# A change to a kernel

A Trainium2 kernel in raw Bass. Each change is traced through the code before it is run; then its result is given, and at the end why.

## The inputs

From the reference program:

~~~python
D_MODEL = 1024
BATCH = 1
SEQ = 256
DEPTH = 2
N_MIXERS = 3
BLOCK = 128
RMS_EPS = 1e-6
SWA_HEADS = 16
SWA_KV_HEADS = 2
SWA_HEAD_DIM = 64
SWA_WINDOW = 128
REL_BUCKETS = 32
REL_MAX_DIST = 128
SB_HEADS = 16
SB_HEAD_DIM = 64
MLA_HEADS = 16
MLA_NOPE_DIM = 64
MLA_ROPE_DIM = 32
MLA_V_DIM = 64
MLA_Q_RANK = 384
MLA_KV_RANK = 256
ROPE_THETA = 10000.0
FFN_DIM = 2816
N_EXPERTS = 8
TOP_K = 2
EXPERT_DIM = 3584
kernel_name = 'hybrid_swa_stickbreak_mla_moe_trunk'
_drawn_inputs = setup_inputs
def setup_inputs(seed: int = 0) -> dict:
    key = jax.random.key(seed)
    ks = jax.random.split(key, 24)
    f32 = jnp.float32
    nA, nB, nC = _n_layers_of(0), _n_layers_of(1), _n_layers_of(2)
    n_dense, n_moe = len(range(0, DEPTH, 2)), len(range(1, DEPTH, 2))
    def w(k, shape, fan_in):
        return jax.random.normal(k, shape, f32) * (fan_in ** -0.5)
    def gain(k, shape):
        return 1.0 + 0.02 * jax.random.normal(k, shape, f32)
    qkv_a = (SWA_HEADS + 2 * SWA_KV_HEADS) * SWA_HEAD_DIM
    mla_down = MLA_Q_RANK + MLA_KV_RANK + MLA_ROPE_DIM
    return {
        'x': jax.random.normal(ks[0], (BATCH, SEQ, D_MODEL), f32),
        'rel_bias': 0.5 * jax.random.normal(ks[1], (REL_BUCKETS, SWA_HEADS), f32),
        'attn_norm': gain(ks[2], (DEPTH, D_MODEL)),
        'ffn_norm': gain(ks[3], (DEPTH, D_MODEL)),
        'final_norm': gain(ks[4], (D_MODEL,)),
        'swa_w_qkv': w(ks[5], (nA, D_MODEL, qkv_a), D_MODEL),
        'swa_b_qkv': 0.02 * jax.random.normal(ks[6], (nA, qkv_a), f32),
        'swa_sinks': 0.5 * jax.random.normal(ks[7], (nA, SWA_HEADS), f32),
        'swa_w_o': w(ks[8], (nA, SWA_HEADS * SWA_HEAD_DIM, D_MODEL), SWA_HEADS * SWA_HEAD_DIM),
        'sb_w_qkv': w(ks[9], (nB, D_MODEL, 3 * SB_HEADS * SB_HEAD_DIM), D_MODEL),
        'sb_w_o': w(ks[10], (nB, SB_HEADS * SB_HEAD_DIM, D_MODEL), SB_HEADS * SB_HEAD_DIM),
        'mla_w_down': w(ks[11], (nC, D_MODEL, mla_down), D_MODEL),
        'mla_q_norm': gain(ks[12], (nC, MLA_Q_RANK)),
        'mla_w_uq': w(ks[13], (nC, MLA_Q_RANK, MLA_HEADS * (MLA_NOPE_DIM + MLA_ROPE_DIM)), MLA_Q_RANK),
        'mla_kv_norm': gain(ks[14], (nC, MLA_KV_RANK)),
        'mla_w_ukv': w(ks[15], (nC, MLA_KV_RANK, MLA_HEADS * (MLA_NOPE_DIM + MLA_V_DIM)), MLA_KV_RANK),
        'mla_w_o': w(ks[16], (nC, MLA_HEADS * MLA_V_DIM, D_MODEL), MLA_HEADS * MLA_V_DIM),
        'ffn_w_gate': w(ks[17], (n_dense, D_MODEL, FFN_DIM), D_MODEL),
        'ffn_w_up': w(ks[18], (n_dense, D_MODEL, FFN_DIM), D_MODEL),
        'ffn_w_down': w(ks[19], (n_dense, FFN_DIM, D_MODEL), FFN_DIM),
        'moe_router': w(ks[20], (n_moe, D_MODEL, N_EXPERTS), D_MODEL),
        'moe_w_gate': w(ks[21], (n_moe, N_EXPERTS, D_MODEL, EXPERT_DIM), D_MODEL),
        'moe_w_up': w(ks[22], (n_moe, N_EXPERTS, D_MODEL, EXPERT_DIM), D_MODEL),
        'moe_w_down': w(ks[23], (n_moe, N_EXPERTS, EXPERT_DIM, D_MODEL), EXPERT_DIM),
    }
def setup_inputs(seed=0):
    import zlib
    import numpy as np
    out = dict(_drawn_inputs(seed))
    spreads = {}
    factors = {'final_norm': 2.872, 'swa_sinks': 5.349}
    for name, (base, spread) in spreads.items():
        noise = np.random.default_rng([zlib.crc32(name.encode()), seed]).standard_normal(out[name].shape)
        drawn = base * np.exp(spread * noise) if base else spread * noise
        out[name] = __import__('jax').numpy.asarray(drawn.astype(out[name].dtype))
    for name, factor in factors.items():
        out[name] = (out[name] * factor).astype(out[name].dtype)
    return out
~~~

## The kernel

This version passes the check below. Parts that the changes do not touch are left out, as marked.

~~~python
from contextlib import ExitStack
import numpy as np
import concourse.bass as bass
from concourse import mybir
F32 = mybir.dt.float32
F32R = mybir.dt.float32r
I32 = mybir.dt.int32
ALU = mybir.AluOpType
ACT = mybir.ActivationFunctionType
AX = mybir.AxisListType
P = 128
SEQ, D = 256, 1024
TB = SEQ // P
DT = D // P
HALF = 512
DH = D // HALF
H, HD = 16, 64
FT = H * HD // P
KV = 2
WINDOW = 128
GROUP = 4
BUCKETS, MAX_DIST = 32, 128
FFN = 2816
FFN_TILES = FFN // P
E, EDIM = 8, 3584
BLOCKS = EDIM // HALF
BT = HALF // P
CAP = P
PASSES = -(-SEQ // CAP)
EPS = 1e-6
SCALE = HD ** -0.5
MASKED = -1e30
SOFT_TOP = 30.0
NORM_ORDER = [(tb, dh) for dh in range(DH) for tb in range(TB)]
HALF_T = DT // 2
RAW = 7
SPLIT = 3
FFN_BLOCKS = -(-FFN_TILES // BT)
def block_order(blocks):
    order = []
    for b in range(blocks):
        order += [("gate", b), ("up", b)] + ([("down", b - 1)] if b else [])
    return order + [("down", blocks - 1)]
def unit_ends():
    ends, at = [], {}
    def add(name, *keys):
        at[name] = len(ends)
        ends.extend(keys)
# ... lines 49 to 67 left out
ENDS, AT = unit_ends()
N_MOE = AT["moe"]
MOE_UNITS = len(ENDS) - N_MOE
assert MOE_UNITS % RAW == 0 and MOE_UNITS % SPLIT == 0
COUNTED = np.cumsum([key is None for key in ENDS]).tolist()
MOE_COUNTED = COUNTED[-1] - COUNTED[N_MOE - 1]
def end(name):
    n = AT[name]
    later = [v for v in list(AT.values()) + [len(ENDS)] if v > n]
    return min(later) - 1
C_IDENT, C_TRI, C_BEFORE, C_FLIP, C_IOTA = 0, P, 2 * P, 3 * P, 4 * P
C_DESC = C_IOTA + CAP
C_COLS = C_DESC + E
def constants():
    c = np.zeros((P, C_COLS), np.float32)
    i, j = np.arange(P)[:, None], np.arange(P)[None, :]
    c[:, C_IDENT:C_IDENT + P] = i == j
    c[:, C_TRI:C_TRI + P] = -(i >= j).astype(np.float32)
    c[:, C_BEFORE:C_BEFORE + P] = i < j
    c[:, C_FLIP:C_FLIP + P] = i + j == P - 1
    c[:, C_IOTA:C_IOTA + CAP] = np.arange(CAP)
    c[:, C_DESC:C_DESC + E] = E - np.arange(E)
    return c
def bucket_rows():
    dist = (-np.arange(2 * WINDOW)) % WINDOW
    exact = BUCKETS // 2
    far = np.maximum(dist, 1).astype(np.float32)
    large = exact + (np.log(far / np.float32(exact)) / np.float32(np.log(MAX_DIST / exact))
                     * np.float32(BUCKETS - exact)).astype(np.int32)
    bucket = np.where(dist < exact, dist, np.minimum(large, BUCKETS - 1))
    return (np.arange(BUCKETS)[:, None] == bucket[None, :]).astype(np.float32)
class Uses:
    def __init__(self):
        self.at, self.fills, self.frees, self.next = {}, [0] * 8, [0] * 8, 0
    def use(self, key, bank=None, counted=True):
        if bank is None:
            bank = self.next
            self.next = (bank + 1) % 8
        self.at[key] = (bank, self.fills[bank], self.frees[bank])
        self.fills[bank] += 1
        self.frees[bank] += counted
LAST = H // GROUP - 1
SWA_STEPS = ([("scores", 0), ("scores", 1)]
             + [s for g in range(LAST - 1) for s in
                ([("scores", g + 2), ("transpose", g)] + ([("values", g - 1)] if g else []))]
             + [("transpose", LAST - 1), ("values", LAST - 2), ("project", 0), ("values", LAST - 1),
                ("transpose", LAST), ("project", 1), ("values", LAST)])
def plan():
    u = Uses()
    u.use("bias rows")
    def transposed(name):
        for j in range(4):
            u.use((name, j))
# ... lines 121 to 129 left out
    for step, g in SWA_STEPS:
# ... lines 131 to 137 left out
        elif step == "values":
            u.use(("oT0", g), u.at[("oT0", g - 1)][0] if g == H // GROUP - 1 else None)
        else:
            for tb in range(TB):
# ... lines 142 to 147 left out
    for tb in range(TB):
# ... lines 149 to 165 left out
        for tb in range(TB):
# ... lines 167 to 189 left out
USES, FILLS, FREES = plan()
IN_LOOP = {"g", "u", "y", "gates", "gather", "scatter", "hidT"}
def looped(key):
    return (key if isinstance(key, str) else key[0]) in IN_LOOP
class Steps:
    def __init__(self, engine, sem):
        self.engine, self.sem, self.n, self.i, self.each = engine, sem, 0, None, 0
    def mark(self, instruction):
        instruction.then_inc(self.sem, 1)
        self.n += 1
    def settle(self):
        self.engine.wait_ge(self.sem, self.n if self.i is None else self.i * self.each + self.n)
    def loop(self, i, each):
        self.i, self.each, self.start = i, each, self.n
    def end(self):
        assert self.n - self.start == self.each, (self.n - self.start, self.each)
def build(nc, a):
    ctx = ExitStack()
    with ctx:
        def sb(name, shape, dt=F32):
            return ctx.enter_context(nc.sbuf_tensor(name, shape, dt))
        def sem(name):
            return ctx.enter_context(nc.semaphore(name))
# ... lines 213 to 244 left out
        rstd = sb("rstd", [P, TB])
        peak = sb("peak", [P, 3, TB, GROUP])
        shift = sb("shift", [P, 3, TB, GROUP])
        sink_gap = sb("sink_gap", [P, 3, TB, GROUP])
        sink_exp = sb("sink_exp", [P, 3, TB, GROUP])
        row_sum = sb("row_sum", [P, 3, TB, GROUP])
        total = sb("total", [P, 3, TB, GROUP])
        inverse = sb("inverse", [P, 3, TB, GROUP])
        route = sb("route", [P, 12, TB, E])
        picks = sb("picks", [P, 12, TB])
# ... lines 255 to 262 left out
        before = consts[:, C_BEFORE:C_BEFORE + P]
# ... lines 264 to 270 left out
        bias_rows = work[0:H, H * WINDOW:H * WINDOW + 2 * WINDOW]
        w0 = 3 * P * GROUP
        score = [area.rearrange("p (a k) -> p a k", a=GROUP) for area in
                 (work[:, 0:w0], work[:, w0:2 * w0], h[:, :, :].rearrange("p t d -> p (t d)")[:, 0:w0])]
        probT = work[:, 2 * w0:3 * w0].rearrange("p (a c k) -> p a c k", a=GROUP, c=3)
        probs = work[:, 2 * w0:3 * w0]
        kT = kv_area[:, 0:2048].rearrange("p (t s) -> p t s", t=FT)
# ... lines 278 to 296 left out
        bank = ctx.enter_context(nc.psum_tensor("bank", [P, 8, HALF], F32))
        bias_dram = nc.dram_tensor("bias_dram", [H, 2 * WINDOW], F32)
        raw_full = [sem(f"raw_full{n}") for n in range(RAW)]
        high_done = sem("high_done")
        low_done = sem("low_done")
        units_used = sem("units_used")
        minus_sinks_ready = sem("minus_sinks_ready")
        final_rstd = sem("final_rstd")
        psum_full = [sem(f"psum_full{n}") for n in range(8)]
        psum_free = [sem(f"psum_free{n}") for n in range(8)]
        x_loaded = [sem(f"x_loaded{tb}") for tb in range(TB)]
        consts_loaded = sem("consts_loaded")
        biases_loaded = sem("biases_loaded")
        rel_loaded = sem("rel_loaded")
        small_loaded = sem("small_loaded")
        gain_loaded = sem("gain_loaded")
        input_high_ready = sem("input_high_ready")
        f_high_ready = sem("f_high_ready")
        f_low_ready = sem("f_low_ready")
        gathered_high_ready = sem("gathered_high_ready")
        ones_set = sem("ones_set")
        rows_ready = sem("rows_ready")
        rows_stored = sem("rows_stored")
        hankel_loaded = sem("hankel_loaded")
        bias_ready = sem("bias_ready")
        sumsq_ready = sem("sumsq_ready")
        total_sq_ready = sem("total_sq_ready")
        root_ready = sem("root_ready")
        h_ready = sem("h_ready")
        k_swa_ready = sem("k_swa_ready")
        max_ready = sem("max_ready")
        exp_done = sem("exp_done")
        inverse_ready = sem("inverse_ready")
        probs_ready = sem("probs_ready")
        z_ready = sem("z_ready")
        clamped_ready = sem("clamped_ready")
        soft_ready = sem("soft_ready")
        fail_ready = sem("fail_ready")
        stick_used = sem("stick_used")
        masks_ready = sem("masks_ready")
        gap_ready = sem("gap_ready")
        gap_exp = sem("gap_exp")
        picks_ready = sem("picks_ready")
        items_ready = sem("items_ready")
        place_ready = sem("place_ready")
        gathered_ready = [sem(f"gathered_ready{q}") for q in range(2)]
        weighted_ready = sem("weighted_ready")
        act_steps = sem("act_steps")
        dve_steps = sem("dve_steps")
        trunk_done = sem("trunk_done")
        final_sumsq = sem("final_sumsq")
        eps_set = sem("eps_set")
        final_root = sem("final_root")
        result_ready = sem("result_ready")
        stored = sem("stored")
        def begin(pe, key, i=None):
            b, _, n = USES[key]
            if looped(key):
                pe.wait_ge(psum_free[b], i * FREES[b] + n)
            elif n > 0:
                pe.wait_ge(psum_free[b], n)
            return bank[:, b, :]
        def filled(ins, key):
            ins.then_inc(psum_full[USES[key][0]], 1)
        def full(eng, key, i=None):
            b, n, _ = USES[key]
            eng.wait_ge(psum_full[b], i * FILLS[b] + (n + 1) if looped(key) else n + 1)
            return bank[:, b, :]
        def freed(ins, key):
            ins.then_inc(psum_free[USES[key][0]], 1)
        def taken(eng, key, i=None):
            b, _, n = USES[key]
            eng.wait_ge(psum_free[b], i * FREES[b] + (n + 1) if looped(key) else n + 1)
        def used(eng, n, i=None):
            key = ENDS[n]
            if key is not None:
                full(eng, key, i)
            elif n < N_MOE:
                eng.wait_ge(units_used, COUNTED[n])
            else:
                eng.wait_ge(units_used, i * MOE_COUNTED + COUNTED[n])
        def through(n, i):
            return n + 1 if i is None else i * MOE_UNITS + (n + 1)
        narrow = {n: 2 * KV * HD for n in (AT["qkv0"] + 4, AT["qkv0"] + 5)}
        for kind in ("gate", "up"):
            for n in range(2):
                narrow[AT[("ffn", kind, FFN_BLOCKS - 1)] + n] = FFN - (FFN_BLOCKS - 1) * HALF
        def make_high(act, n, i=None):
            r = n % RAW
            value = 16 * (n // RAW + 1)
            act.wait_ge(raw_full[r], value if i is None else i * (16 * MOE_UNITS // RAW) + value)
            if n >= SPLIT:
                used(act, n - SPLIT, i)
            c = narrow.get(n, HALF)
            nc.scalar.copy(high[n % SPLIT][:, :, 0:c], raw[r][:, :, 0:c]).then_inc(high_done, 1)
        def make_low(dve, n, i=None):
            dve.wait_ge(high_done, through(n, i))
            c = narrow.get(n, HALF)
            nc.vector.tensor_tensor(low[n % SPLIT][:, :, 0:c], raw[n % RAW][:, :, 0:c],
                                    high[n % SPLIT][:, :, 0:c].bitcast(F32), ALU.subtract).then_inc(low_done, 1)
        def hidden(b):
            if b < FFN_BLOCKS - 1:
                return hid_high[:, :], hid_low[:, :]
            return [t[:, 0:HALF // SEQ, :].rearrange("p t s -> p (t s)") for t in (inT_high, inT_low)]
        def by_rows(slot):
            return slot[:, :, :].rearrange("p (t c) n -> p t (c n)", c=DH)
        block = ctx.enter_context(nc.Block())
        @block.sync
        def _(sp):
            for tb in range(TB):
                sp.dma_start(x[:, tb, :], a["x"][0, tb * P:(tb + 1) * P, :]).then_inc(x_loaded[tb], 16)
            sp.dma_start(gain_row[:, :], a["attn_norm"][0:1].to_broadcast([P, D])).then_inc(gain_loaded, 16)
            def load(n, dst, src, i=None):
                if i is not None or n >= RAW:
                    sp.wait_ge(low_done, through(n - RAW, i))
                sp.dma_start(dst, src).then_inc(raw_full[n % RAW], 16)
            def columns(n, w, c0, c1, i=None):
                for k in range(2):
                    r0 = k * HALF_T * P
                    load(n + k, raw[(n + k) % RAW][:, :, 0:c1 - c0],
                         w[r0:r0 + HALF_T * P, c0:c1].rearrange("(t p) n -> p t n", p=P), i)
            def quarters(n, w, c0):
                for k in range(2):
                    for dh in range(DH):
                        m, r0, lo = n + DH * k + dh, k * HALF_T * P, c0 + dh * HALF
                        load(m, raw[m % RAW][:, :, :],
                             w[r0:r0 + HALF_T * P, lo:lo + HALF].rearrange("(t p) n -> p t n", p=P))
            def rows(n, w, r0, r1, i=None):
                for k in range((r1 - r0) // (2 * P)):
                    lo = r0 + 2 * k * P
                    load(n + k, by_rows(raw[(n + k) % RAW]), w[lo:lo + 2 * P, :].rearrange("(t p) n -> p t n", p=P), i)
            w = a["swa_w_qkv"][0]
            for n in range(3):
                columns(AT["qkv0"] + 2 * n, w, n * HALF, min((n + 1) * HALF, w.shape[1]))
                if n == 0:
                    sp.dma_start(bias_tiles[:, :], a["swa_b_qkv"][0, 0:(H + KV) * HD].rearrange("(t p) -> t p", p=P)).then_inc(biases_loaded, 16)
                    sp.dma_start(v_bias[:, :], a["swa_b_qkv"][:, (H + KV) * HD:]).then_inc(small_loaded, 16)
                    sp.dma_start(sinks[:, :], a["swa_sinks"].to_broadcast([P, H])).then_inc(small_loaded, 16)
                    sp.dma_start(router[:, :, :], a["moe_router"][0].rearrange("(t p) e -> p t e", p=P)).then_inc(small_loaded, 16)
            quarters(AT["wo0"], a["swa_w_o"][0], 0)
            for kind, b in block_order(FFN_BLOCKS):
                lo, hi = b * HALF, min((b + 1) * HALF, FFN)
                (rows if kind == "down" else columns)(AT[("ffn", kind, b)], a["ffn_w_" + kind][0], lo, hi)
            for n in range(4):
                columns(AT["q1"] + 2 * n, a["sb_w_qkv"][0], n * HALF, (n + 1) * HALF)
            quarters(AT["v1"], a["sb_w_qkv"][0], 2 * D)
            quarters(AT["wo1"], a["sb_w_o"][0], 0)
            def expert_loads(e, i):
                for kind, b in block_order(BLOCKS):
                    lo, hi = b * HALF, (b + 1) * HALF
                    whole = a["moe_w_" + kind][0]
                    if kind == "down":
                        rows(AT[("moe", kind, b)], whole[bass.ds(e, 1), lo:hi, :].rearrange("o f d -> (o f) d"), 0, HALF, i)
                    else:
                        columns(AT[("moe", kind, b)], whole[bass.ds(e, 1), :, lo:hi].rearrange("o d f -> (o d) f"), 0, HALF, i)
            with sp.Fori(0, E) as i:
                expert_loads(i, i)
            sp.wait_ge(items_ready, 1)
            items = sp.value_load(n_items[0:1, 0:1], min_val=E, max_val=PASSES * E)
            with sp.If(items > E):
                with sp.Fori(E, items, E) as before_pass:
                    with sp.Fori(0, E) as e:
                        expert_loads(e, before_pass + e)
            for tb in range(TB):
                sp.wait_ge(result_ready, tb + 1)
                sp.dma_start(a["out"][0, tb * P:(tb + 1) * P, :], h[:, tb, :]).then_inc(stored, 16)
            sp.wait_ge(stored, 16 * TB)
        @block.gpsimd
        def _(pool):
            nc.gpsimd.memset(eps[:, :], EPS).then_inc(eps_set, 1)
            nc.gpsimd.memset(ones[:, :], 1.0).then_inc(ones_set, 1)
            nc.gpsimd.memset(minus_ones[:, :], -1.0).then_inc(ones_set, 1)
            for n in range(4):
                taken(pool, ("toeplitz", n))
            nc.gpsimd.affine_select(out=bias_mask[:, :, WINDOW:2 * WINDOW], in_=toeplitz, compare_op=ALU.is_ge,
                                    fill=MASKED, base=0, pattern=[[0, H], [-1, WINDOW]],
                                    channel_multiplier=1).then_inc(bias_ready, 1)
            nc.gpsimd.affine_select(out=bias_mask[:, :, 0:WINDOW], in_=toeplitz, compare_op=ALU.is_gt,
                                    fill=MASKED, base=0, pattern=[[0, H], [1, WINDOW]],
                                    channel_multiplier=-1).then_inc(bias_ready, 1)
            for g in range(H // GROUP):
                s, m = score[g % 3], g % 3
                pool.wait_ge(inverse_ready, g + 1)
                for tb, c0, c1 in ((1, 0, 2 * P), (0, 2 * P, 3 * P)):
                    inv = inverse[:, m, tb, :].unsqueeze(2).to_broadcast([P, GROUP, c1 - c0])
                    ins = nc.gpsimd.tensor_tensor(s[:, :, c0:c1], s[:, :, c0:c1], inv, ALU.mult)
                ins.then_inc(probs_ready, 1)
        @block.scalar
        def _(act):
            def load_gain(k):
                row = [None, a["ffn_norm"][0:1], a["attn_norm"][1:2], a["ffn_norm"][1:2],
                       a["final_norm"].rearrange("(o d) -> o d", o=1)][k]
                act.wait_ge(h_ready, TB * DH * k)
                act.dma_start(gain_row[:, :], row.to_broadcast([P, D])).then_inc(gain_loaded, 16)
            act.dma_start(rel[:, :], a["rel_bias"]).then_inc(rel_loaded, 16)
            act.dma_start(onehot, a["onehot"]).then_inc(rel_loaded, 16)
            act.dma_start(consts[:, :], a["consts"]).then_inc(consts_loaded, 16)
            steps = Steps(act, act_steps)
            highs = [0]
            def split_to(n):
                while highs[0] <= n:
                    make_high(act, highs[0])
                    highs[0] += 1
            def norm(k, name=None):
                nc.scalar.preload_act_table(ACT.Sqrt)
                def squares(tb, dh):
                    if name is None:
                        act.wait_ge(x_loaded[tb], 16)
                    else:
                        taken(act, (name, dh, tb))
                    cols = slice(dh * HALF, (dh + 1) * HALF)
                    nc.scalar.activation(h[:, tb, cols], x[:, tb, cols], ACT.Square,
                                         accum_out=sumsq[:, tb, dh:dh + 1]).then_inc(sumsq_ready, 1)
                def square_root(tb):
                    act.wait_ge(total_sq_ready, TB * k + tb + 1)
                    nc.scalar.activation(root[:, tb:tb + 1], total_sq[:, tb:tb + 1], ACT.Sqrt, scale=1.0 / D,
                                         bias=eps[:, :]).then_inc(root_ready, 1)
                for tb, dh in NORM_ORDER[:-1]:
# ... lines 515 to 518 left out
            def input_part_high(name, j):
                b = full(act, (name, j))
                nc.scalar.copy(inT_high[:, 2 * j:2 * j + 2, :].rearrange("p t s -> p (t s)"), b).then_inc(input_high_ready, 1)
            def input_high(name):
                for j in range(4):
                    input_part_high(name, j)
# ... lines 525 to 544 left out
            split_to(end("qkv0") + SPLIT)
            for g in range(H // GROUP + 3):
                if g < H // GROUP:
                    s, m = score[g % 3], g % 3
                    act.wait_ge(max_ready, g + 1)
                    for n in range(GROUP):
                        for tb, c0, c1 in ((1, 0, 2 * P), (0, 2 * P, 3 * P)):
                            nc.scalar.activation(s[:, n, c0:c1], s[:, n, c0:c1], ACT.Exp,
                                                 bias=shift[:, m, tb, n:n + 1],
                                                 accum_out=row_sum[:, m, tb, n:n + 1])
                    nc.scalar.activation(sink_exp[:, m, :, :], sink_gap[:, m, :, :], ACT.Exp).then_inc(exp_done, 1)
                if g >= 3:
                    input_part_high("oT0", g - 3)
                if 2 <= g < H // GROUP + 2:
                    for t in range(3):
                        b = full(act, ("pT", g - 2, t))
                        freed(nc.scalar.copy(probs[:, t * HALF:(t + 1) * HALF], b), ("pT", g - 2, t))
                if g == H // GROUP + 1:
                    split_to(AT["wo0"] + SPLIT)
            split_to(end("wo0") + SPLIT - 1)
# ... lines 565 to 568 left out
            def ffn_high(b):
                cols = 2 * HALF if b < FFN_BLOCKS - 1 else HALF
                for c in range(cols // HALF):
                    taken(act, ("fu", b, c))
                if b == FFN_BLOCKS - 1:
                    full(act, ("fu", b, 0))
                elif b >= 1:
                    used(act, end(("ffn", "down", b - 1)))
                nc.scalar.copy(hidden(b)[0], f_prod[:, 0:cols]).then_inc(f_high_ready, 1)
# ... lines 578 to 597 left out
            def log_one_plus_exp(b):
                act.wait_ge(clamped_ready, b + 1)
                steps.mark(nc.scalar.activation(soft[b % 2], soft[b % 2], ACT.Exp))
                steps.settle()
                nc.scalar.activation(soft[b % 2], soft[b % 2], ACT.Ln, bias=1.0).then_inc(soft_ready, 1)
# ... lines 603 to 630 left out
            def gathered_part(name, q, i=None):
                b = full(act, (name, q), i)
                nc.scalar.copy(gathered_high[:, 4 * q:4 * q + 4, :],
                               b.rearrange("p (t s) -> p t s", t=4)).then_inc(gathered_high_ready, 1)
            def item(i, last):
                def hidden_high(b):
                    p = full(act, ("hidT", b), i)
                    nc.scalar.copy(hid_high[:, 0:HALF], p).then_inc(input_high_ready, 1)
                done = [SPLIT]
                def split_to(n):
                    while done[0] <= (min(n, MOE_UNITS - 1) if last else n):
                        make_high(act, N_MOE + done[0], i)
                        done[0] += 1
# ... lines 644 to 681 left out
        def _(dve):
            V = nc.vector
            steps = Steps(dve, dve_steps)
            lows = [0]
            def split_to(n):
                while lows[0] <= n:
                    make_low(dve, lows[0])
                    lows[0] += 1
            def add_to_x(key, tb, dh, i=None):
                b = full(dve, key, i)
                part = x[:, tb, dh * HALF:(dh + 1) * HALF]
                ins = V.tensor_tensor(part, part, b, ALU.add)
                freed(ins, key)
                return ins
            def norm(k, name=None, units=()):
                def inverse_root(tb, sums):
                    dve.wait_ge(sumsq_ready, sums)
                    V.tensor_tensor(total_sq[:, tb:tb + 1], sumsq[:, tb, 0:1], sumsq[:, tb, 1:2],
                                    ALU.add).then_inc(total_sq_ready, 1)
                    dve.wait_ge(root_ready, TB * k + tb + 1)
                    steps.mark(V.reciprocal(rstd[:, tb:tb + 1], root[:, tb:tb + 1]))
                def scaled(tb):
                    for dh in range(DH):
                        cols = slice(dh * HALF, (dh + 1) * HALF)
                        V.scalar_tensor_tensor(h[:, tb, cols], x[:, tb, cols], rstd[:, tb:tb + 1], gain_row[:, cols],
                                               ALU.mult, ALU.mult).then_inc(h_ready, 1)
                before = len(NORM_ORDER) * k
                for n, (tb, dh) in enumerate(NORM_ORDER):
# ... lines 710 to 724 left out
            def input_part_low(name, j):
                inputs[0] += 1
                dve.wait_ge(input_high_ready, inputs[0])
                part = slice(2 * j, 2 * j + 2)
                b = bank[:, USES[(name, j)][0], :].rearrange("p (t s) -> p t s", t=2)
                freed(V.tensor_tensor(inT_low[:, part, :], b, inT_high[:, part, :].bitcast(F32), ALU.subtract), (name, j))
            def input_low(name):
                for j in range(4):
                    input_part_low(name, j)
# ... lines 734 to 739 left out
            dve.wait_ge(small_loaded, 48)
            V.tensor_scalar(minus_sinks[:, :].rearrange("p (g f j) -> p g f j", g=H // GROUP, f=2),
                            sinks[:, :].rearrange("p (g j f) -> p g f j", g=H // GROUP, f=2),
                            -1.0, None, ALU.mult).then_inc(minus_sinks_ready, 1)
            taken(dve, "biases")
            split_to(SPLIT - 1)
            for j in range(FT // 2):
                split_to(AT["qkv0"] + j // 2 * 2 + SPLIT)
                b = full(dve, ("q", j))
                for s in range(2):
                    t = 2 * j + s
                    ins = V.tensor_scalar(qT[:, t, :], b[:, s * SEQ:(s + 1) * SEQ], biases[:, t:t + 1], SCALE,
                                          ALU.add, ALU.mult)
                freed(ins, ("q", j))
            split_to(end("qkv0") + 2)
# ... lines 755 to 761 left out
            split_to(end("qkv0") + SPLIT)
            V.tensor_scalar(mask_scale[:, :], ident, -MASKED, None, ALU.mult).then_inc(masks_ready, 1)
            V.tensor_copy(mask_tri[:, :], tri).then_inc(masks_ready, 1)
            dve.wait_ge(bias_ready, 2)
            dve.wait_ge(minus_sinks_ready, 1)
            for g in range(H // GROUP + 3):
                if g < H // GROUP:
                    s, m = score[g % 3], g % 3
                    for half in range(2):
                        first = GROUP * g + half
                        for kind, c0, c1 in (("s1", 0, 2 * P), ("s0", 2 * P, 3 * P)):
                            b = full(dve, (kind, g, half))
                            n = c1 - c0
                            freed(V.tensor_tensor(s[:, 2 * half:2 * half + 2, c0:c1],
                                                  b[:, 0:2 * n].rearrange("p (j k) -> p j k", j=2),
                                                  bias_mask[:, first:first + 3:2, 2 * P - n:2 * P], ALU.add),
                                  (kind, g, half))
                    for half in range(2):
                        for kind in ("s1", "s0"):
                            taken(dve, (kind, g, half))
                    V.tensor_reduce(peak[:, m, 1, :], s[:, :, 0:2 * P], axis=AX.X, op=ALU.max)
                    steps.mark(V.tensor_reduce(peak[:, m, 0, :], s[:, :, 2 * P:3 * P], axis=AX.X, op=ALU.max))
                    steps.settle()
                    ms = minus_sinks[:, GROUP * g:GROUP * (g + 1)].unsqueeze(1).to_broadcast([P, TB, GROUP])
                    steps.mark(V.scalar_tensor_tensor(shift[:, m, :, :], peak[:, m, :, :], -1.0, ms, ALU.mult, ALU.min))
                    steps.settle()
                    V.tensor_tensor(sink_gap[:, m, :, :], shift[:, m, :, :], ms, ALU.subtract).then_inc(max_ready, 1)
                if 1 <= g <= H // GROUP:
                    m = (g - 1) % 3
                    dve.wait_ge(exp_done, g)
                    steps.mark(V.tensor_tensor(total[:, m, :, :], row_sum[:, m, :, :], sink_exp[:, m, :, :], ALU.add))
                    steps.settle()
                    V.reciprocal(inverse[:, m, :, :], total[:, m, :, :]).then_inc(inverse_ready, 1)
                if g >= 3:
                    if g == H // GROUP + 2:
                        split_to(AT["wo0"] + SPLIT)
                    input_part_low("oT0", g - 3)
            norm(1, "wo0", [AT["wo0"] + dh + 1 + SPLIT for dh in range(DH)])
            split_to(end("wo0") + SPLIT)
            input_low("hT1")
            def ffn_low(b):
                cols = 2 * HALF if b < FFN_BLOCKS - 1 else HALF
                dve.wait_ge(f_high_ready, b + 1)
                V.tensor_tensor(hidden(b)[1], f_prod[:, 0:cols], hidden(b)[0].bitcast(F32),
                                ALU.subtract).then_inc(f_low_ready, 1)
            for kind, b in block_order(FFN_BLOCKS):
                split_to(end(("ffn", kind, b)) + SPLIT - 1)
                if kind == "up":
                    for c in range(2 if b < FFN_BLOCKS - 1 else 1):
                        p = full(dve, ("fu", b, c))
                        taken(dve, ("fg", b, c))
                        dve.wait_ge(f_low_ready, b) if b else None
                        cols = slice(c * HALF, (c + 1) * HALF)
                        freed(V.tensor_tensor(f_prod[:, cols], f_silu[:, cols], p, ALU.mult), ("fu", b, c))
                    if b in (0, FFN_BLOCKS - 1):
                        ffn_low(b)
                elif kind == "down" and b < FFN_BLOCKS - 2:
                    ffn_low(b + 1)
            norm(2, "fy")
            split_to(end(("ffn", "down", FFN_BLOCKS - 1)) + SPLIT)
            input_low("hT2")
            for j in range(FT // 2):
                split_to(AT["q1"] + j // 2 * 2 + SPLIT)
                b = full(dve, ("q1", j))
                freed(V.tensor_scalar(qT[:, 2 * j:2 * j + 2, :].rearrange("p t s -> p (t s)"), b, SCALE, None,
                                      ALU.mult), ("q1", j))
            split_to(end("k1") + SPLIT - 1)
            def clamp(b):
                lo = 2 * b % 6
                dve.wait_ge(z_ready, b + 1)
                V.tensor_scalar(soft[b % 2], bank[:, lo:lo + 2, 0:3 * P], SOFT_TOP, None, ALU.min).then_inc(clamped_ready, 1)
            def soft_plus(b):
                lo = 2 * b % 6
                dve.wait_ge(soft_ready, b + 1)
                if b >= 2:
                    for half in range(2):
                        full(dve, ("z", b - 2, half))
                V.tensor_tensor(fail[b % 2], bank[:, lo:lo + 2, 0:3 * P], soft[b % 2], ALU.max).then_inc(fail_ready, 1)
# ... lines 840 to 863 left out
            def link(ins):
                steps.mark(ins)
                steps.settle()
            def wide(v):
                return v.unsqueeze(2).to_broadcast([P, TB, E])
            dsc = desc.unsqueeze(1).to_broadcast([P, TB, E])
            R = [route[:, n, :, :] for n in range(12)]
            K = [picks[:, n, :] for n in range(12)]
# ... lines 872 to 877 left out
            def largest(values, top, first, spare):
                link(V.tensor_reduce(top, values, axis=AX.X, op=ALU.max))
                link(V.tensor_tensor(spare[0], values, wide(top), ALU.is_equal))
                link(V.tensor_tensor(spare[0], spare[0], dsc, ALU.mult))
                link(V.tensor_reduce(spare[1], spare[0], axis=AX.X, op=ALU.max))
                link(V.tensor_tensor(first, spare[0], wide(spare[1]), ALU.is_equal))
            largest(logits, K[0], R[1], (R[2], K[1]))
            link(V.scalar_tensor_tensor(R[3], R[1], -3e38, logits, ALU.mult, ALU.add))
            largest(R[3], K[2], R[4], (R[5], K[3]))
            V.tensor_tensor(K[4], K[2], K[0], ALU.subtract).then_inc(gap_ready, 1)
            V.tensor_tensor(R[6], R[1], R[4], ALU.add).then_inc(picks_ready, 1)
            b = full(dve, "places")
            link(V.scalar_tensor_tensor(R[9], b[:, 0:TB * E].rearrange("p (t e) -> p t e", t=TB), 1.0, R[6],
                                        ALU.add, ALU.mult))
            link(V.tensor_scalar(posm[:, :, :], R[9], -1.0, None, ALU.add))
            def choose(e):
                steps.mark(V.tensor_copy(pcol[:, :, :], posm[:, :, e]))
                steps.settle()
                for tb in range(TB):
                    ins = V.tensor_scalar(place[:, tb, :], iota, pcol[:, tb, :], None, ALU.is_equal)
                ins.then_inc(place_ready, 1)
            def choose_weights(e):
                steps.mark(V.tensor_copy(ccol[:, :, :], comb[:, :, e]))
                steps.settle()
            def gathered_part(name, q, value):
                dve.wait_ge(gathered_high_ready, value)
                part = slice(4 * q, 4 * q + 4)
                b = bank[:, USES[(name, q)][0], :].rearrange("p (t s) -> p t s", t=4)
                V.tensor_tensor(gathered_low[:, part, :], b, gathered_high[:, part, :].bitcast(F32),
                                ALU.subtract).then_inc(gathered_ready[q], 1)
            def item(i, last):
                def hidden_low(b):
                    dve.wait_ge(input_high_ready, i * BLOCKS + (inputs[0] + b + 1))
                    freed(V.tensor_tensor(hid_low[:, 0:HALF], bank[:, USES[("hidT", b)][0], :],
                                          hid_high[:, 0:HALF].bitcast(F32), ALU.subtract), ("hidT", b))
                for tb in range(TB):
                    ins = V.tensor_scalar(weighted[:, tb, :], iota, pcol[:, tb, :], ccol[:, tb, :],
                                          ALU.is_equal, ALU.mult)
                ins.then_inc(weighted_ready, 1)
                done = [SPLIT]
                def split_to(n):
                    while done[0] <= (min(n, MOE_UNITS - 1) if last else n):
                        make_low(dve, N_MOE + done[0], i)
                        done[0] += 1
                for kind, b in block_order(BLOCKS):
# ... lines 923 to 927 left out
                    elif kind == "up":
                        p = full(dve, ("u", b), i)
                        taken(dve, ("g", b), i)
                        freed(V.tensor_tensor(e_prod[b % 2], e_silu[b % 2], p[0:CAP, :], ALU.mult), ("u", b))
                        if b == 0 and not last:
                            dve.wait_ge(weighted_ready, i + 1)
# ... lines 934 to 951 left out
            for n in range(1, PASSES):
                V.tensor_scalar(crowd[:, n:n + 1], crowd[:, 0:1], float(n * CAP), float(E), ALU.is_gt, ALU.mult)
            link(V.memset(crowd[:, PASSES:PASSES + 1], float(E)))
            link(V.tensor_reduce(crowd[:, PASSES + 1:PASSES + 2], crowd[:, 1:PASSES + 1], axis=AX.X, op=ALU.add))
# ... lines 956 to 958 left out
            link(V.reciprocal(K[7], K[6]))
            link(V.tensor_tensor(K[8], K[5], K[7], ALU.mult))
            link(V.tensor_tensor(R[7], R[1], wide(K[7]), ALU.mult))
            link(V.tensor_tensor(R[8], R[4], wide(K[8]), ALU.mult))
            link(V.tensor_tensor(comb[:, :, :], R[7], R[8], ALU.add))
            choose_weights(slice(0, 1))
# ... lines 965 to 978 left out
            for tb in range(TB):
                V.scalar_tensor_tensor(h[:, tb, :], x[:, tb, :], rstd[:, tb:tb + 1], gain_row[:, :],
                                       ALU.mult, ALU.mult).then_inc(result_ready, 1)
        @block.tensor
        def _(pe):
            def mm(out, lhsT, rhs, start, stop, **kw):
                return nc.tensor.matmul(out, lhsT, rhs, start=start, stop=stop, **kw)
            def unit(n, i=None):
                pe.wait_ge(low_done, through(n, i))
                return high[n % SPLIT], low[n % SPLIT]
            def used_up(ins, n):
                if ENDS[n] is None:
                    ins.then_inc(units_used, 1)
            def product(out, left, right, start, stop, **kw):
                mm(out, left[0], right[0], start, False, **kw)
                mm(out, left[0], right[1], False, False, **kw)
                return mm(out, left[1], right[0], False, stop, **kw)
            arriving = []
            def inputs(t, cols):
                while arriving and arriving[0][1] <= t // 2:
                    taken(pe, arriving.pop(0))
                return inT_high[:, t, cols], inT_low[:, t, cols]
# ... lines 1001 to 1003 left out
            def transposed(src, name, ready=None):
                for tb in range(TB):
                    for j in range(4):
                        if ready is not None and j % 2 == 0:
                            ready(tb * DH + j // 2 + 1)
                        b = begin(pe, (name, j)) if tb == 0 else bank[:, USES[(name, j)][0], :]
                        for s in range(2):
                            t = 2 * j + s
                            ins = nc.tensor.transpose(b[:, s * SEQ + tb * P:s * SEQ + (tb + 1) * P],
                                                      src[:, tb, t * P:(t + 1) * P], ident)
                        if tb == TB - 1:
                            filled(ins, (name, j))
            def keep_clock(key, n):
                b = begin(pe, key)
                for _ in range(n):
                    mm(b, ident, consts[:, 0:HALF], True, True)
            def transposed_h(k):
                if k > 0:
                    keep_clock((f"hT{k}", 3), 3)
                transposed(h, f"hT{k}", lambda n: pe.wait_ge(h_ready, TB * DH * k + n))
                arriving.extend((f"hT{k}", j) for j in range(4))
                if k > 0:
                    keep_clock((None, ("fg", 0, 0), ("q1", 0), "logits by expert")[k], 2 if k < 3 else 1)
            def from_heads(k):
                arriving.extend((f"oT{k}", j) for j in range(4))
            every = slice(0, SEQ)
            def tokens(tb):
                return slice(tb * P, (tb + 1) * P)
# ... lines 1032 to 1078 left out
                w = unit(n0 + k)
                b = begin(pe, "k") if k == 0 else bank[:, USES["k"][0], :]
                for t in range(HALF_T):
                    ins = product(b[:, 0:SEQ], (w[0][:, t, 0:P], w[1][:, t, 0:P]), inputs(HALF_T * k + t, every),
                                  k == 0 and t == 0, k == 1 and t == HALF_T - 1)
                if k == 1:
                    filled(ins, "k")
                b = begin(pe, "v") if k == 0 else bank[:, USES["v"][0], :]
                for tb in range(TB):
                    out = b[:, tb * P:(tb + 1) * P]
                    if k == 0:
                        mm(out, ones[0:1, :], v_bias[:, :], tb == 0, False, skip_group_check=True)
                    for t in range(HALF_T):
                        ins = product(out, inputs(HALF_T * k + t, tokens(tb)), (w[0][:, t, P:2 * P], w[1][:, t, P:2 * P]),
                                      False, k == 1 and t == HALF_T - 1, skip_group_check=True)
                if k == 1:
                    filled(ins, "v")
                used_up(ins, n0 + k)
            def swa_scores(g):
                kv = g * GROUP // (H // KV)
                taken(pe, ("q", g))
                for half in range(2):
                    p0 = half * HD
                    for kind, tb, n in (("s1", 1, 2 * P), ("s0", 0, P)):
                        b = begin(pe, (kind, g, half))
                        for j in range(2):
                            ins = mm(b[:, j * n:(j + 1) * n], qT[p0:p0 + HD, 2 * g + j, tb * P:(tb + 1) * P],
                                     kT_swa[p0:p0 + HD, kv, 0:n], True, True)
                        filled(ins, (kind, g, half))
            def swa_transpose(g):
                s = score[g % 3].rearrange("p a k -> p (a k)")
                pe.wait_ge(probs_ready, g + 1)
                for t in range(3):
                    b = begin(pe, ("pT", g, t))
                    for c in range(4):
                        ins = nc.tensor.transpose(b[:, c * P:(c + 1) * P], s[:, (4 * t + c) * P:(4 * t + c + 1) * P], ident)
                    filled(ins, ("pT", g, t))
            def swa_values(g):
                kv = g * GROUP // (H // KV)
                for t in range(3):
                    taken(pe, ("pT", g, t))
                b = begin(pe, ("oT0", g)).rearrange("p (j s) -> p j s", j=2)
                for half in range(2):
                    for tb, parts in ((0, ((2, 0),)), (1, ((0, 0), (1, 1)))):
                        for c, kb in parts:
                            ins = mm(b[half * HD:(half + 1) * HD, :, tb * P:(tb + 1) * P],
                                     v_swa[:, kb, kv * HD:(kv + 1) * HD], probT[:, 2 * half:2 * half + 2, c, :],
                                     c == parts[0][0], c == parts[-1][0])
                filled(ins, ("oT0", g))
            pe.wait_ge(k_swa_ready, 1)
            taken(pe, "v")
            swa = {"scores": swa_scores, "transpose": swa_transpose, "values": swa_values}
            projects = [n for n, (step, _) in enumerate(SWA_STEPS) if step == "project"]
            def swa_steps(first, last):
                for step, g in SWA_STEPS[first:last]:
                    swa[step](g)
            swa_steps(0, projects[0])
            from_heads(0)
            by_tokens("wo0", AT["wo0"], (lambda: swa_steps(projects[0] + 1, projects[1]),
                                         lambda: swa_steps(projects[1] + 1, len(SWA_STEPS)), None, None))
            transposed_h(1)
            def ffn_down(b):
                n0 = AT[("ffn", "down", b)]
# ... lines 1142 to 1170 left out
            def sb_scores(n):
                taken(pe, ("q1", n // 2))
                taken(pe, ("k1", n // 2))
                for half in range(2):
                    p0 = half * HD
                    b = begin(pe, ("z", n, half))
                    mm(b[:, 0:SEQ], kT[p0:p0 + HD, n, 0:P], qT[p0:p0 + HD, n, :], True, False, skip_group_check=True)
                    mm(b[:, SEQ:SEQ + P], kT[p0:p0 + HD, n, P:SEQ], qT[p0:p0 + HD, n, P:SEQ], False, False,
                       skip_group_check=True)
                    for c in (0, SEQ):
                        ins = mm(b[:, c:c + P], mask_scale[:, :], mask_tri[:, :], False, False, skip_group_check=True)
                ins.then_inc(z_ready, 1)
            def sb_sums(n):
                pe.wait_ge(fail_ready, n + 1)
                for half in range(2):
                    b = bank[:, USES[("z", n, half)][0], :]
                    f = fail[n % 2][:, half, :]
                    mm(b[:, 0:SEQ], tri, f[:, 0:SEQ], False, False, skip_group_check=True)
                    mm(b[:, P:SEQ], minus_ones[:, :], f[:, SEQ:SEQ + P], False, False, skip_group_check=True)
                    ins = mm(b[:, SEQ:SEQ + P], tri, f[:, SEQ:SEQ + P], False, True, skip_group_check=True)
                    filled(ins, ("z", n, half))
# ... lines 1192 to 1245 left out
            def gather(name, i=None):
                for q in range(2):
                    b = begin(pe, (name, q), i)
                    for n in range(4):
                        for tb in range(TB):
                            t = 4 * q + n
                            ins = mm(b[:, n * CAP:(n + 1) * CAP], h[:, tb, t * P:(t + 1) * P], place[:, tb, :],
                                     tb == 0, tb == TB - 1)
                    filled(ins, (name, q))
# ... lines 1255 to 1268 left out
            def transposed_hidden(b, i):
                taken(pe, ("u", b), i)
                out = begin(pe, ("hidT", b), i)
                for s in range(BT):
                    ins = nc.tensor.transpose(out[:, s * CAP:(s + 1) * CAP], e_prod[b % 2][:, s * P:(s + 1) * P],
                                              ident[0:CAP, 0:CAP])
                filled(ins, ("hidT", b))
# ... lines 1276 to 1334 left out
INPUTS = ["x", "rel_bias", "attn_norm", "ffn_norm", "final_norm", "swa_w_qkv", "swa_b_qkv", "swa_sinks", "swa_w_o",
          "sb_w_qkv", "sb_w_o", "ffn_w_gate", "ffn_w_up", "ffn_w_down", "moe_router", "moe_w_gate", "moe_w_up",
          "moe_w_down"]
def kernel(**inputs):
    import concourse.bacc as bacc
    from concourse.bass_utils import run_bass_kernel_spmd
    nc = bacc.Bacc("TRN2", target_bir_lowering=False, num_devices=1)
    arrays = {name: np.ascontiguousarray(inputs[name]) for name in INPUTS}
    arrays["consts"] = constants()
    arrays["onehot"] = bucket_rows()
    a = {name: nc.dram_tensor(f"in_{name}", v.shape, F32, kind="ExternalInput").ap() for name, v in arrays.items()}
    a["out"] = nc.dram_tensor("result", (1, SEQ, D), F32, kind="ExternalOutput").ap()
    build(nc, a)
    result = run_bass_kernel_spmd(nc, [{f"in_{name}": v for name, v in arrays.items()}], core_ids=[0])
    return result.results[0]["result"]
~~~

## The check

Each version is built for the chip and then run in the instruction-level simulator with its race detector on. The run must end, and the outputs must be finite and agree with the reference within bounds. A version can fail by a data race, a semaphore race, a deadlock, NaN or inf, wrong values, a read of memory that it has not written, or a refusal by the build. The simulator fills memory that was never written with NaN and refuses most reads of bytes that still belong to an earlier tile.

## Change 1, to the kernel above

~~~diff
--- before.py
+++ after.py
@@ -400,6 +400,12 @@
             return [t[:, 0:HALF // SEQ, :].rearrange("p t s -> p (t s)") for t in (inT_high, inT_low)]
         def by_rows(slot):
             return slot[:, :, :].rearrange("p (t c) n -> p t (c n)", c=DH)
+        def probabilities(engine, g):
+            s = score[g % 3]
+            for tb, c0, c1 in ((1, 0, 2 * P), (0, 2 * P, 3 * P)):
+                inv = inverse[:, g % 3, tb, :].unsqueeze(2).to_broadcast([P, GROUP, c1 - c0])
+                ins = engine.tensor_tensor(s[:, :, c0:c1], s[:, :, c0:c1], inv, ALU.mult)
+            ins.then_inc(probs_ready, 1)
         block = ctx.enter_context(nc.Block())
         @block.sync
         def _(sp):
@@ -474,13 +480,9 @@
             nc.gpsimd.affine_select(out=bias_mask[:, :, 0:WINDOW], in_=toeplitz, compare_op=ALU.is_gt,
                                     fill=MASKED, base=0, pattern=[[0, H], [1, WINDOW]],
                                     channel_multiplier=-1).then_inc(bias_ready, 1)
-            for g in range(H // GROUP):
-                s, m = score[g % 3], g % 3
+            for g in range(LAST):
                 pool.wait_ge(inverse_ready, g + 1)
-                for tb, c0, c1 in ((1, 0, 2 * P), (0, 2 * P, 3 * P)):
-                    inv = inverse[:, m, tb, :].unsqueeze(2).to_broadcast([P, GROUP, c1 - c0])
-                    ins = nc.gpsimd.tensor_tensor(s[:, :, c0:c1], s[:, :, c0:c1], inv, ALU.mult)
-                ins.then_inc(probs_ready, 1)
+                probabilities(nc.gpsimd, g)
         @block.scalar
         def _(act):
             def load_gain(k):
@@ -792,6 +794,9 @@
                     steps.mark(V.tensor_tensor(total[:, m, :, :], row_sum[:, m, :, :], sink_exp[:, m, :, :], ALU.add))
                     steps.settle()
                     V.reciprocal(inverse[:, m, :, :], total[:, m, :, :]).then_inc(inverse_ready, 1)
+                    if g - 1 == LAST:
+                        dve.wait_ge(inverse_ready, g)
+                        probabilities(V, LAST)
                 if g >= 3:
                     if g == H // GROUP + 2:
                         split_to(AT["wo0"] + SPLIT)
~~~

### Trace

1. Hunks, in order.
 - Hunk 1 adds helper `probabilities(engine, g)`: two in-place multiplies on `score[g % 3]` by `inverse[:, g % 3, ...]`, and one increment of `probs_ready` on the second.
 - Hunk 2 shortens the Pool loop from four groups to `range(LAST)`. `LAST = H // GROUP - 1` = 3, so Pool now serves g = 0, 1, 2.
 - Hunk 3 puts group 3 on the Vector queue. It comes right after the reciprocal of loop trip g = 4, behind `dve.wait_ge(inverse_ready, g)`.
 - Touched: `score[0]` (3 % 3 = 0, `work[:, 0:1536]`), `inverse[:, 0]`, and the semaphores `inverse_ready` and `probs_ready`. No PSUM bank and no shape changes.

2. Names and operands. `score`, `inverse` and `probs_ready` are all bound in `build` before the helper is defined, and `V = nc.vector` is bound in the DVE body. The operands are fp32 in SBUF: `s[:, :, c0:c1]` is [128, 4, 256] or [128, 4, 128], and `inv` is broadcast to the same shape. All start at partition 0, so the two SBUF inputs share a quadrant and the Trainium skill's hang rule for two Vector inputs does not apply. The instruction is legal on this engine.

3. Is `inverse` visible when DVE reads it? The reciprocal of trip g = 4 writes `inverse[:, 0]` with `.then_inc(inverse_ready, 1)`. Only DVE increments this semaphore, once each in trips 1, 2, 3 and 4, so the value 4 means the fourth reciprocal has completed. The added line waits for `g` = 4. The Trainium skill warns that a same-engine read after write on the Vector engine needs a semaphore; `dve.wait_ge(inverse_ready, g)` is that wait.

4. Is `score[0]` ready? ACT writes the Exp of group 3 into `score[0]` and then marks `exp_done`, which DVE awaits as `dve.wait_ge(exp_done, g)` with g = 4 just before. ACT's queue is strict FIFO, and the marked instruction is the last of the group's. The writes of Pool for group 0 to the same bytes precede `transpose 0`, which precedes `scores 3` on PE, on whose bank DVE's bias add for group 3 depends. No access to those bytes is left open.

5. Does the single increment cover both multiplies? They touch disjoint columns, 0:256 and 256:384, and the increment sits on the second. The Vector queue is strict FIFO, so its completion stands for the first as well.

6. Who now increments `probs_ready`, and who waits on it? The increments are Pool g = 0, Pool g = 1, Pool g = 2, and DVE group 3. The waits are in `swa_transpose`: `pe.wait_ge(probs_ready, g + 1)`, that is 1, 2, 3, 4. Before the change all four increments came from one in-order queue, so value n named group n-1. Now two queues feed the count. The question is whether DVE's increment can come before Pool's third.

7. The PE order from `SWA_STEPS` with LAST = 3: scores 0, scores 1, scores 2, transpose 0, scores 3, transpose 1, values 0, transpose 2, values 1, project 0, values 2, transpose 3, project 1, values 3.

8. DVE's path to its increment, trip by trip.
 - Trip 3: it takes the banks of `scores 3`, reduces, and raises `max_ready` to 4. It then waits `exp_done` 3, and its reciprocal raises `inverse_ready` to 3. This is what releases Pool's group 2 (`pool.wait_ge(inverse_ready, 3)`).
 - Still in trip 3: `input_part_low("oT0", 0)` waits for ACT's high part of oT0 0. That needs `values 0`, behind `transpose 1`, behind `probs_ready` ≥ 2. So Pool's groups 0 and 1 are ordered before trip 4.
 - Trip 4: the `g < H // GROUP` part is skipped. It waits `exp_done` 4, adds, settles, takes the reciprocal (`inverse_ready` 4), waits for it, runs the two multiplies, and increments `probs_ready`. Only afterwards comes `input_part_low("oT0", 1)`.

9. Does any wait on that path imply that Pool's group 2 is finished?
 - `exp_done` 4: ACT trip 3 waits `max_ready` 4, runs its Exps, and increments. Before that, ACT trip 2 took the `pT 0` banks, which need only `probs_ready` 1. Nothing here concerns group 2.
 - `input_high_ready` for oT0 0: needs `values 0`, which PE issues before `transpose 2`.
 - `steps.settle()` and `inverse_ready` 4: DVE's own counts.
 - The first thing on DVE that depends on Pool's group 2 is oT0 1 (`values 1` follows `transpose 2`), and it stands after the increment in the same trip.
 The order is therefore absent.

10. The failure, with values. After trip 3, `probs_ready` is 2 and Pool is multiplying `score[2]`. PE has finished `values 0` and sits at `transpose 2`, waiting for 3. DVE finishes group 3 and raises the count to 3. PE's wait for 3 can be met by DVE's increment while Pool is still writing `score[2]`, and the transposes then read it half scaled. The wait for 3 can thus be met by either of two increments.

11. Is the window real in time? Pool handles 4 × 384 = 1536 elements, and the Trainium skill gives about 2.6 cycles per element for two inputs, roughly 3.3 µs at 1.2 GHz. DVE in the meantime may still be waiting on oT0 0, and then has small operations and about 1536 elements of its own, so Pool often ends first. Timing may hide wrong values, but it supplies no ordering; a detector that works by ordering does not depend on who wins. The shared SBUF port also gives no semaphore order.

12. The remaining waits. `transpose 3` waits for 4, which needs all four increments, so it is sound. No deadlock: DVE's increment needs nothing from `transpose 2`, and four increments still arrive. `transpose 0` needs 1 and `transpose 1` needs 2: DVE's increment is after both by step 8, so those two are unambiguous. Left-out lines (755 to 761 and the `by_tokens` body) lie outside this path as printed.

13. Weighing. The operands, the visibility of `inverse` and the reuse of `score[0]` all hold. The one fault is `probs_ready` ≥ 3, which Pool's group 2 or DVE's group 3 can meet with nothing between them. It holds on every schedule as a missing order; the stale read of `score[2]` is its possible consequence. The forecast is a semaphore race on `probs_ready`, ahead of any data race.

Verdict before the run: it fails with a semaphore race (chance of passing: 6 in 100).

### Result

The version failed with a semaphore race.

~~~text
SemaphoreRace: DVE (I-1989) increments semaphore 152:probs_ready from 3 to 4 and is not ordered after PE (I-3361)'s wait for it >= 3, which can be met by Pool (I-787) (incremented it to 3) and also by this update: on hardware the wait may pass after either.
~~~

## Trying a fix

Step 9 found it: DVE (I-1989) raises `probs_ready` from 3 to 4 with nothing ordering it after Pool (I-787)'s increment to 3, so PE (I-3361)'s wait for 3 is ambiguous. DVE must await `LAST` first; this keeps group 3 on Vector and every count unchanged.

~~~diff
--- before.py
+++ after.py
@@ -796,4 +796,5 @@
                     V.reciprocal(inverse[:, m, :, :], total[:, m, :, :]).then_inc(inverse_ready, 1)
                     if g - 1 == LAST:
+                        dve.wait_ge(probs_ready, LAST)
                         dve.wait_ge(inverse_ready, g)
                         probabilities(V, LAST)
~~~

DVE's wait for 3 counts exactly Pool's three increments, since DVE's own comes later in its queue. DVE's increment is then ordered after the increments that PE's waits for 1, 2 and 3 count, and the wait for 4 still needs all four. The new risk is a deadlock, but Pool's group 2 needs only `inverse_ready` 3, raised in trip 3. A second fault, hidden behind this one, is the main remaining doubt. Chance of passing: 93 in 100.

The patched version passed the check.

The pass confirms that DVE's wait for `LAST` removes the semaphore race and shows no second fault; the patched version was not run on a chip. The patch cures the fault but adds more order than needed: it gives up any overlap of DVE's group 3 multiplies with Pool's group 2, though only the increment needs that order. "DVE must await `LAST` first" is too strong: a separate semaphore for group 3 would also do.

## Why change 1 failed

Rule, from the message and the way counted waits work: an increment that a wait did not count is safe if it is ordered after the wait, or after the increments that the wait counted. Before the change Pool alone raised `probs_ready`, in group order, so each count named its group. By the code a chip could be harmed: PE could transpose `score[2]` while Pool still scales it. How often is not run.

The trace in hindsight. Steps 8 and 9 decided it: they walked DVE's waits before the increment and found that oT0 0 covers only Pool's groups 0 and 1, while oT0 1 stands too late. Step 11's remark that Pool often ends first is an estimate; the message agrees with it for that run, and the detector objects all the same. The stale read of `score[2]` was not shown by a run. The patched version excludes it by order, since the count cannot reach 3 before Pool's third increment.

To carry over. When part of a loop moves to another engine but keeps incrementing the same counting semaphore, check for each wait that does not need the new engine's increment whether that increment is ordered after the wait or after the increments that the wait counts; if neither, the count no longer says whose work is done.
